# A change to a kernel

A Trainium2 kernel in raw Bass. Each change is traced through the code before it is run; then its result is given, and at the end why.

## The inputs

From the reference program:

~~~python
D_MODEL = 2048
BATCH = 1
SEQ = 256
DEPTH = 1
GRID_W = 64
CTX_LEN = 256
EPS = 1e-6
RWKV_HEADS = 16
RWKV_HEAD = 64
RWKV_DIM = RWKV_HEADS * RWKV_HEAD
DECAY_LORA = 96
AAA_LORA = 96
GATE_LORA = 256
N_DIR = 2
DECAY_SCALE = math.exp(-0.5)
LNX_EPS = 64e-5
MLA_HEADS = 16
Q_LORA = 512
KV_LORA = 512
QK_NOPE = 128
QK_ROPE = 64
V_HEAD = 128
ROPE_THETA = 10000.0
ATTN_SCALE = (QK_NOPE + QK_ROPE) ** -0.5
Q_BLOCK = 128
D_FF = 5632
CONV_W = 3
N_BRANCH = 2
RWKV_IN = 3 * RWKV_DIM + N_DIR * DECAY_LORA + N_DIR * AAA_LORA + GATE_LORA
MLA_IN = Q_LORA + KV_LORA + QK_ROPE
GATE_IN = N_BRANCH * D_MODEL
D_IN = RWKV_IN + MLA_IN + GATE_IN
RWKV_SPLITS = [RWKV_DIM, 2 * RWKV_DIM, 3 * RWKV_DIM,
               3 * RWKV_DIM + N_DIR * DECAY_LORA,
               3 * RWKV_DIM + N_DIR * (DECAY_LORA + AAA_LORA)]
DEPTH_2 = 2
D_MIX = D_MODEL
SSD_WIDTH = D_MIX // 2
SSD_HEAD_DIM = 64
SSD_HEADS = SSD_WIDTH // SSD_HEAD_DIM
SSD_GROUPS = 2
SSD_STATE = 128
SSD_CONV = 4
def setup_inputs(seed=0):
    out = dict(first_inputs(seed))
    for name, value in second_inputs(seed + 1).items():
        if name != "x":
            out[name + "_2"] = value
    return out
def setup_inputs(seed=0):
    import zlib
    import numpy as np
    out = dict(_drawn_inputs(seed))
    spreads = {}
    factors = {'norm_mix_pre': 4.386,
     'norm_mix_post': 7.419,
     'norm_ffn_pre': 6.316,
     'norm_ffn_post': 8.0,
     'rwkv_k_k': 6.653,
     'rwkv_k_a': 5.606,
     'rwkv_lnx_w': 8.0,
     'rwkv_lnx_b': 7.663,
     'mla_q_norm': 8.0,
     'mla_kv_norm': 8.0,
     'gate_b': 8.0,
     'ffn_conv_b': 8.0,
     'norm_w_2': 3.899,
     'ssd_conv_b_2': 4.838,
     'ssd_norm_w_2': 6.78,
     'cfm_conv_b_2': 8.0,
     'cfm_ln_w_2': 8.0,
     'cfm_ln_b_2': 8.0,
     'att_q_norm_w_2': 8.0,
     'att_k_norm_w_2': 8.0,
     'att_lambda_q1_2': 8.0,
     'att_lambda_k1_2': 8.0,
     'att_lambda_q2_2': 5.026,
     'att_lambda_k2_2': 3.764,
     'att_subln_w_2': 8.0,
     'ssd_d_2': 64.0}
    for name, (base, spread) in spreads.items():
        noise = np.random.default_rng([zlib.crc32(name.encode()), seed]).standard_normal(out[name].shape)
        drawn = base * np.exp(spread * noise) if base else spread * noise
        out[name] = __import__('jax').numpy.asarray(drawn.astype(out[name].dtype))
    for name, factor in factors.items():
        out[name] = (out[name] * factor).astype(out[name].dtype)
    return out
~~~

## The kernel

This version passes the check below. Parts that the changes do not touch are left out, as marked.

~~~python
import math
from contextlib import ExitStack, contextmanager
import numpy as np
import concourse.bass as bass
from concourse import mybir
F32 = mybir.dt.float32
ACT = mybir.ActivationFunctionType
ALU = mybir.AluOpType
AX = mybir.AxisListType.X
P = 128
T = 256
D = 2048
DC = D // P
EPS = 1e-6
R_DIM, R_HEADS, R_HEAD = 1024, 16, 64
RC = R_DIM // P
# ... lines 17 to 20 left out
ATTN_SCALE = (NOPE + ROPE) ** -0.5
FF = 5632
FB = FF // 512
FC = FF // P
DEPTH_2 = 2
S_HEADS, S_STATE = 16, 128
CFM_K = 31
A_HEADS = 4
SLOTS = 4
GATE_EARLY = 28
WK = 4
TILE = WK * 512
def _tiles(w):
    k, n = w.shape
    kp, npad = -(-k // 512) * 512, -(-n // 512) * 512
    if (kp, npad) != (k, n):
        wp = np.zeros((kp, npad), np.float32)
        wp[:k, :n] = w
        w = wp
    t = w.reshape(kp // 512, WK, P, npad // 512, 512).transpose(3, 0, 2, 1, 4)
    return t.reshape(-1, P, TILE)
def _columns(v):
    v = np.asarray(v)
    return v.reshape(-1, P).T
def _pack_weights(a):
# ... lines 46 to 51 left out
    for j in range(4):
        out += [_tiles(ada[:, D + 512 * j:D + 512 * (j + 1)]), _tiles(ada[:, 512 * j:512 * (j + 1)])]
    kv = lambda n: _tiles(w[:, R_DIM + 512 * n:R_DIM + 512 * (n + 1)])
    out += [kv(2), kv(1), _tiles(w[:, 0:R_DIM // 2]), kv(3), _tiles(w[:, o:o + 4 * DLORA])]
    out += [_tiles(w[:, r_in + Q_LORA:r_in + Q_LORA + KV_LORA]), _tiles(w[:, r_in:r_in + Q_LORA]), _tiles(w[:, R_DIM // 2:R_DIM])]
    uq = a['mla_w_uq'][0].reshape(Q_LORA, M_HEADS, NOPE + ROPE)
    ukv = a['mla_w_ukv'][0].reshape(KV_LORA, M_HEADS, NOPE + VH)
    for g in range(M_HEADS // 4):
        h = slice(4 * g, 4 * g + 4)
# ... lines 61 to 68 stand in the diff
        xbc, s = 1024, 1024 + 1536
        z, x, bc = w[:, :xbc], w[:, xbc:xbc + 1024], w[:, xbc + 1024:s]
# ... lines 71 to 76 stand in the diff
def _pack_gates(a):
    m_in = a['w_in'][0].shape[1] - 2 * D
    w = a['w_in'][0][0:D // 2, m_in:m_in + GATE_EARLY * P]
    return w.reshape(2, WK, P, GATE_EARLY, P).transpose(3, 0, 2, 1, 4).reshape(2 * GATE_EARLY, P, WK * P)
def _pack_front(a):
    o = 3 * R_DIM
    w = a['w_in'][0]
    r_in = o + 4 * DLORA + GLORA
    m_in = r_in + Q_LORA + KV_LORA + ROPE
    kpe = w[:, m_in - ROPE:m_in]
    first = _tiles(w[:, R_DIM:R_DIM + 512])
    second = _tiles(np.concatenate([w[:, o + 4 * DLORA:r_in], kpe, kpe], 1))
    return np.stack([first, second], 1).reshape(8, P, TILE)
POOL_CHUNKS = (0,)
ARENA = 43480
COLS = [('w0', 2 * RC), ('a0', 2 * RC), ('k_k', RC), ('k_a', RC), ('r_k', RC), ('lnx_w', RC), ('lnx_b', RC),
        ('mu_r', RC), ('mu_kv', 2 * RC), ('mu_wa', 4), ('mu_g', 2), ('b_ada', 96),
# ... lines 94 to 106 left out
def _pack_columns(a):
    pad = lambda v: np.concatenate([v, np.zeros((v.shape[0], P - v.shape[1]), np.float32)], 1).reshape(-1)
# ... lines 109 to 111 left out
    parts = {
        'w0': a['rwkv_w0'][0], 'a0': a['rwkv_a0'][0], 'k_k': a['rwkv_k_k'][0], 'k_a': a['rwkv_k_a'][0],
        'r_k': a['rwkv_r_k'][0], 'lnx_w': a['rwkv_lnx_w'][0], 'lnx_b': a['rwkv_lnx_b'][0],
        'mu_r': mu[:R_DIM], 'mu_kv': mu[R_DIM:o], 'mu_wa': pad(mu[o:o + 4 * DLORA].reshape(4, DLORA)),
# ... lines 116 to 119 left out
    return np.concatenate([_columns(np.asarray(parts[n]).reshape(-1)) for n, _ in COLS], 1)
# ... lines 121 to 184 left out
class Line:
    def __init__(self, sem):
        self.sem, self.count, self.turn = sem, {}, {}
    def _value(self, key):
        n = self.count.get(key, 0)
        if key in self.turn:
            i, per = self.turn[key]
            return i * per + n
        return n
    def up(self, eng, by=1):
        key = ('inc', id(eng))
        self.count[key] = self.count.get(key, 0) + by
        return by
    def now(self, eng):
        return self._value(('inc', id(eng)))
    def due(self, eng, by=1):
        key = ('wait', id(eng))
        self.count[key] = self.count.get(key, 0) + by
        return self._value(key)
@contextmanager
def turns(eng, n, per):
    with eng.Fori(0, n) as i:
        before = {}
        for line, k in per.items():
            for role in ('inc', 'wait'):
                key = (role, id(eng))
                before[line, key] = line.count.get(key, 0)
                line.turn[key] = (i, k)
        yield i
        for (line, key), was in before.items():
            moved = line.count.get(key, 0) - was
            assert moved in (0, per[line]), (line.sem, key, moved, per[line])
            if moved:
                line.count[key] = was + moved * n
            del line.turn[key]
def build_program(nc, A, out):
    ctx = ExitStack()
    with ctx:
        ring = ctx.enter_context(nc.sbuf_tensor("ring", [P, SLOTS, WK, 512], F32))
# ... lines 224 to 227 left out
        adac = ctx.enter_context(nc.sbuf_tensor("adac", [P, 96, 2], F32))
        small = ctx.enter_context(nc.sbuf_tensor("small", [P, 64], F32))
        arena = ctx.enter_context(nc.sbuf_tensor("arena", [P, ARENA], F32))
        ps = ctx.enter_context(nc.psum_tensor("ps", [P, 8, 512], F32))
        A = {**A, **{k: nc.dram_tensor(k, [P, DC * T], F32, kind="Internal").ap() for k in ("keep_h", "keep_o")},
# ... lines 233 to 235 left out
        V, S, G, M = nc.vector, nc.scalar, nc.gpsimd, nc.tensor
        def line(name):
            return Line(ctx.enter_context(nc.semaphore(name)))
        def view(off, *dims):
            n = int(np.prod(dims))
            assert off + n <= ARENA, (off, dims)
            v = arena[:, off:off + n]
            if len(dims) == 1:
                return v
            names = "abcde"[:len(dims)]
            return v.rearrange(f"p ({' '.join(names)}) -> p {' '.join(names)}",
                               **{x: d for x, d in zip(names, dims)})
# ... lines 248 to 255 left out
        def K(name, i=0, n=1):
            at = COL[name][0]
            return col[:, at + i:at + i + n]
        def spread(c, *shape):
            return c.unsqueeze(len(c.shape)).to_broadcast([P, *shape])
        def over(m, n, *shape):
            return m.unsqueeze(1).to_broadcast([P, n, *shape])
        dve_step, act_step, pool_step = line("dve_step"), line("act_step"), line("pool_step")
        stage_end = line("stage_end")
        stages = [0]
        filled = [line(f"slot_filled_{s}") for s in range(SLOTS)]
        slot_left = line("tile_left")
        tile_at = [0]
# ... lines 269 to 298 left out
        def per_tiles(n):
            assert n % SLOTS == 0
            return {slot_left: n, **{f: 16 * n // SLOTS for f in filled}}
        def take_tile(pe):
            s = tile_at[0] % SLOTS
            tile_at[0] += 1
            pe.wait_ge(filled[s].sem, filled[s].due(pe, 16))
            return s
        def took(pe, n, k):
            tile_at[0] += n * (k - 1)
        class Banks:
# ... lines 310 to 312 left out
            def per(self, k=1):
                return {x: k for x in self.full + self.free}
        def column_block(pe, b, half, ktiles, moving, subs=((0, 128), (128, 128), (256, 128), (384, 128)), extra=None,
# ... lines 316 to 319 left out
            for kt in range(ktiles):
                if kt < len(before):
                    before[kt]()
                slot = take_tile(pe)
# ... lines 324 to 346 left out
        def rms(X, chunks, width, feats, sq, rstd, bank=0):
            step = max(1, chunks // 4)
# ... lines 349 to 375 left out
        rr = view(16384, RC, T)
# ... lines 377 to 394 left out
        def load_small(a):
            first = 2 * P + 2
# ... lines 397 to 415 left out
        def front_pe(p):
            p.wait_ge(c_ready.sem, 1)
            def ada_tile(g, kt):
                slot = take_tile(p)
# ... lines 420 to 508 left out
        def front_dve(v):
# ... lines 510 to 518 left out
            def step(ins):
                ins.then_inc(dve_step.sem, dve_step.up(v))
                v.wait_ge(dve_step.sem, dve_step.now(v))
# ... lines 522 to 544 left out
            def columns(g, at):
                v.wait_ge(col_mm.sem, g + 1)
                bias = K('b_ada', at, 4).unsqueeze(2).to_broadcast([P, 4, 2])
# ... lines 548 to 576 left out
        def shift(eng, step, X, parts, segs, mu, tmp):
            E = eng
            X, tmp = X[0:parts], tmp[0:parts]
# ... lines 580 to 611 left out
        def late_sums(v, first, last):
            for n in range(first, last):
                s, b, kt = n % LATE_SLOTS, n // 4, n % 4
                v.wait_ge(late_in[s].sem, late_in[s].due(v, 16))
                for k in range(WK):
# ... lines 617 to 619 left out
                    else:
                        v.wait_ge(late_summed.sem, late_summed.now(v))
                        ins = V.scalar_tensor_tensor(part[:, b], late[:, s, k], c, part[:, b], ALU.mult, ALU.add)
# ... lines 623 to 784 left out
        def mla_pe(p):
            slot_of = {}
            def unit(g, u):
# ... lines 788 to 792 left out
                bank = unit_bank(u)
# ... lines 794 to 799 left out
                first = u in ("qr", "qn0", "kn0", "v0")
                if first:
                    slot_of[u[0:2]] = take_tile(p)
                slot = slot_of[u[0] + u[1]] if u[0] != "v" else slot_of["v0"]
# ... lines 804 to 855 left out
            def values(g, h):
                n, bank = 4 * g + h, out_bank(g, h)
# ... lines 858 to 899 left out
        def mla_act(a):
# ... lines 901 to 904 left out
            def exps(g, h):
                b0 = score_banks(g, h)
                a.wait_ge(s_max.sem, 4 * g + h + 1)
                for qt in range(2):
                    ins = S.activation(pr[:, h % 2, qt], ps[:, b0 + qt, :], ACT.Exp,
                                       bias=mx[:, h % 2, 2 + qt:3 + qt], scale=ATTN_SCALE,
# ... lines 911 to 936 left out
        def mla_dve(v):
            def unit_move(g, u):
                b, bank = g % 2, unit_bank(u)
# ... lines 940 to 1015 left out
        HF = 4
        JOBS = 8
        y_acc, k_acc = view(0, RC, T), view(2048, RC, T)
        upw = view(4096, 2, 2, R_DIM)
        RB = 20992
# ... lines 1021 to 1053 left out
        ev = {n: x.sem for n, x in L.items()}
        up_in, rw_zero, ring_free, v_kept = line("up_in"), line("rw_zero"), line("ring_free"), line("v_kept")
        STEPS, LATER = ("z5", "x5", "x5", "z6"), ("fin", "fin", "u", "u")
        GATE_GROUPS = [(0, 4, ("own",) * 4, "own"), (0, 5, ("own",) * 4, "own")]
# ... lines 1058 to 1099 left out
        def rw_sp(sp, first_tiles):
            scr, scr_y, scr_t = A['pack'], A['pack_y'], A['pack_t']
            def load_gates(i):
                for k in range(4):
                    if i > 0:
                        sp.wait_ge(piece_mm.sem, 4 * i - 3 + k)
                    src, dst = A['gates'][4 * i + k], gate_slot(i, k)
                    if len(dst.shape) == 4:
                        src, dst = src.rearrange("p (a c) -> p a c", a=2), dst.rearrange("p a b c -> p a (b c)")
                    else:
                        dst = dst.rearrange("p k n -> p (k n)")
# ... lines 1111 to 1115 left out
            def gates_before(n):
# ... lines 1117 to 1125 left out
                first = gates_by(n, "own") + gates_by(n, "fin") if n > 0 else gates_by(0, "own")[1:]
# ... lines 1127 to 1176 left out
        def rw_pe(p):
            vtok = lambda n, x, h: kv[:, RC + n % 2 * HF + h % 4,
                                      n // 4 * T + x * P + h // 4 * 64:n // 4 * T + x * P + h // 4 * 64 + 64]
            def values():
                p.wait_ge(rw_zero.sem, 3)
                for g in range(8):
                    bank = 1 + g % 7
# ... lines 1184 to 1307 left out
            def gate_pieces(n, spot):
                for i in gates_of(n):
                    bank, spots = GATE_GROUPS[i][1:3]
# ... lines 1311 to 1455 left out
            for n in range(JOBS):
                more = n + 1 < JOBS
# ... lines 1458 to 1492 left out
        def rw_act(a):
# ... lines 1494 to 1506 left out
            def decays(n):
# ... lines 1508 to 1510 left out
                for x in range(2):
                    t = slice(x * P, (x + 1) * P)
                    first, last = (0, P) if direction(n, x) == 0 else (P, 0)
# ... lines 1514 to 1521 left out
            def key_rates(n):
                s, hf, q, i, b = job(n)
                a.wait_ge(ev['a_in'], n + 1)
                for c in range(HF):
                    f = hf * HF + c
                    ins = S.activation(KT[:, b, c], BT[:, b, c], ACT.Identity, scale=K('k_a', f),
                                       bias=one_less[:, f:f + 1])
# ... lines 1529 to 1596 left out
            for n in range(JOBS):
                more = n + 1 < JOBS
# ... lines 1599 to 1634 left out
        def rw_dve(v):
            def step(ins):
                ins.then_inc(dve_step.sem, dve_step.up(v))
                v.wait_ge(dve_step.sem, dve_step.now(v))
# ... lines 1639 to 1650 left out
            def own_keys(q, b0):
                v.wait_ge(ev['kkb_mm'], q + 1)
                for c in range(RC):
                    ins = V.scalar_tensor_tensor(kk_of[q][:, c], kv[:, c, q * T:(q + 1) * T], K('k_k', c),
# ... lines 1655 to 1690 left out
                v.sem_inc(ev['kt_ready'], 1)
# ... lines 1692 to 1718 left out
            def substitute(n, rows):
# ... lines 1720 to 1722 left out
                for j in rows:
# ... lines 1724 to 1729 left out
                    ins = V.tensor_tensor(pk[:, 0:j, j + 1:32], pk[:, 0:j, j + 1:32], t, ALU.add)
# ... lines 1731 to 1747 left out
                    V.tensor_tensor(st, st, spread(fr[:, b, x], HF, 64), ALU.mult).then_inc(ev['s_in'], 1)
                v.wait_ge(ev['s_in'], 2 * n + 2)
            def outputs(n):
                s, hf, q, i, b = job(n)
                y = [y_acc[:, hf * HF:hf * HF + HF, x * P:(x + 1) * P] for x in range(2)]
                bank = lambda k: ps[:, k, :].rearrange("p (c t) -> p c t", c=HF)
                for x in range(2 if i == 1 else 0):
                    v.wait_ge(ev['sr_mm'], 2 * (n - 4) + x + 1)
                    V.tensor_tensor(y[x], y[x], bank(4 + x), ALU.add).then_inc(ev['sr_in'], 1)
                for x in range(2):
                    v.wait_ge(ev['sr_in'], 2 * (n - 4) + 2)
                    v.wait_ge(ev['y_mm'], 2 * (n - 4) + x + 1)
                    V.tensor_tensor(y[x], y[x], bank(2 + x), ALU.add).then_inc(ev['y_in'], 1)
# ... lines 1761 to 1770 left out
            for n in range(JOBS):
                more = n + 1 < JOBS
# ... lines 1773 to 1789 left out
        po = {n: after_front(f"post_{n}") for n in (
# ... lines 1791 to 1795 left out
        bon = view(10240, RC, T)
# ... lines 1797 to 1806 left out
        def merge_pe(p):
# ... lines 1808 to 1815 left out
            def bonuses():
                p.wait_ge(hx_late_in.sem, 16)
                p.wait_ge(po['centred'].sem, 1)
                p.wait_ge(po['bonus'].sem, 1)
                by_head(bon, po['bonus_mm'])
            def variances():
                p.wait_ge(po['squares'].sem, 1)
                p.wait_ge(po['bonus_in'].sem, 1)
# ... lines 1824 to 1826 left out
                mm.then_inc(po['var_mm'].sem, 1)
            def roots():
                p.wait_ge(po['inv_in'].sem, 1)
                for c in range(RC):
                    mm = M.matmul(ps[:, c // 2, c % 2 * T:(c % 2 + 1) * T], headT[:, c], rs16, start=True, stop=True)
                mm.then_inc(po['rs_mm'].sem, 1)
            def gate_products():
                p.wait_ge(po['gls'].sem, 1)
                p.wait_ge(g2_in.sem, 16)
                p.wait_ge(po['scaled'].sem, 1)
# ... lines 1837 to 1840 left out
                mm.then_inc(po['gate_mm'].sem, 1)
            p.wait_ge(ev['sr_in'], 8)
            p.sem_inc(bm.free[1].sem, bm.free[1].up(p))
            column_block(p, bm, 1, 4, lambda kc: gate_h_late[:, kc] if kc < RC else hx_late[:, kc - RC],
# ... lines 1845 to 1853 left out
            p.wait_ge(po['yr_in'].sem, 1)
# ... lines 1855 to 1859 left out
        def merge_act(a):
            def sigmoids(b, src):
                for c in range(4):
                    ins = S.activation(gp[:, 4 * b + c], src(c), ACT.Sigmoid, bias=K('gate_b', 4 * b + c))
                ins.then_inc(gate_in.sem, 1)
            S.activation(gl[:], gl[:], ACT.Sigmoid).then_inc(po['gls'].sem, 1)
            a.wait_ge(ev['y_mm'], 8)
            a.dma_start(vx, A['keep_v'].rearrange("p (c t) -> p c t", c=RC)).then_inc(vx_in.sem, 16)
# ... lines 1868 to 1871 left out
            a.wait_ge(po['centred'].sem, 1)
            S.activation(ysq[:], yc[:], ACT.Square).then_inc(po['squares'].sem, 1)
            a.wait_ge(po['bonus_in'].sem, 1)
            for c in range(RC):
                ins = S.activation(bon[:, c], bon[:, c], ACT.Identity, bias=K('lnx_b', c))
            ins.then_inc(po['biased'].sem, 1)
            a.wait_ge(po['var_in'].sem, 1)
            S.activation(rs16, rs16, ACT.Sqrt).then_inc(po['root'].sem, 1)
            a.wait_ge(bm.full[1].sem, 1)
            sigmoids(EARLY_BLOCKS, lambda c: ps[:, 4 + c, 0:T])
            a.wait_ge(gate_in.sem, 1)
            a.sem_inc(bm.free[1].sem, bm.free[1].up(a))
            a.wait_ge(po['rs_mm'].sem, 1)
            a.dma_start(gp[:, 16:GATE_EARLY].rearrange("p c t -> p (c t)"), A['keep_g'][:, 16 * T:GATE_EARLY * T])\
                .then_inc(parts_in[1].sem, 16)
            for b in range(EARLY_BLOCKS):
                a.wait_ge(gate_sum.sem, b + 1)
# ... lines 1889 to 1899 stand in the diff
                full[h] += 1
                v.wait_ge(bm.full[h].sem, full[h])
                return ps[:, 4 * h:4 * h + 4, 0:T]
            def gates(b):
                h = GATE_HALF[b]
                kept = gp[:, 4 * b:4 * b + 4]
                v.wait_ge(parts_in[b // 4].sem, 16)
# ... lines 1907 to 1912 stand in the diff
            v.wait_ge(vx_in.sem, 16)
            V.scalar_tensor_tensor(as4(bon), all4(0), 0.5, as4(vx), ALU.mult, ALU.mult).then_inc(po['bonus_in'].sem, 1)
            v.wait_ge(po['var_mm'].sem, 1)
            V.tensor_scalar(rs16, ps[64:80, 0, 0:T], 1.0 / R_HEAD, LNX_EPS, ALU.mult, ALU.add).then_inc(po['var_in'].sem, 1)
            v.wait_ge(po['root'].sem, 1)
            V.reciprocal(rs16, rs16).then_inc(po['inv_in'].sem, 1)
            v.wait_ge(po['rs_mm'].sem, 1)
            v.wait_ge(po['centred'].sem, 1)
            for c in range(RC):
                ins = V.scalar_tensor_tensor(yc[:, c], ps[:, c // 2, c % 2 * T:(c % 2 + 1) * T], K('lnx_w', c), yc[:, c],
                                             ALU.mult, ALU.mult)
            ins.then_inc(po['scaled'].sem, 1)
            v.wait_ge(po['scaled'].sem, 1)
            v.wait_ge(po['biased'].sem, 1)
            V.tensor_tensor(yc[:], yc[:], bon[:], ALU.add).then_inc(dve_step.sem, dve_step.up(v))
            v.wait_ge(dve_step.sem, dve_step.now(v))
            gates(0)
            v.wait_ge(po['gate_mm'].sem, 1)
            V.tensor_tensor(as4(yR), as4(yc), all4(0), ALU.mult).then_inc(po['yr_in'].sem, 1)
            v.wait_ge(po['yr_in'].sem, 1)
# ... lines 1933 to 1949 left out
        def again(name):
            return Line(spent_left.pop())
# ... lines 1952 to 1956 left out
        def pairs(p, n, ktiles, moving, banks=None):
            banks = banks or win
            with turns(p, n, {**per_tiles(2 * ktiles), **banks.per()}):
                for h in range(2):
                    column_block(p, banks, h, ktiles, moving)
            took(p, 2 * ktiles, n)
        xT, oM, hs = view(0, DC, T), view(4096, DC, T), view(16384, DC, T + 1)
        oS, rsx, rs2 = view(8192, DC, T), view(12288, T), view(12800, T)
# ... lines 1965 to 1970 left out
        bw, bf = Banks("out", again), Banks("ffn", again)
        def wait(eng, name, n=1):
            eng.wait_ge(nb[name].sem, nb[name].due(eng, n))
        def root_table(a):
            S.activation(warm, K('gate_b', 0, 2), ACT.Square).then_inc(act_step.sem, act_step.up(a))
            a.wait_ge(act_step.sem, act_step.now(a))
            S.activation(warm, warm, ACT.Sqrt).then_inc(act_step.sem, act_step.up(a))
        def out_pe(p, ktiles, moving, before, second=None, squares=4):
# ... lines 1979 to 1982 left out
            wait(p, "acc")
            for c in range(4):
                M.matmul(ps[:, 0, 0:T], C('ones'), sq4[:, 0, c], start=(c == 0), stop=False)
            wait(p, "sq", squares)
# ... lines 1987 to 1990 left out
        def out_act(a):
            for b in range(4):
                a.wait_ge(bw.full[b % 2].sem, bw.full[b % 2].due(a))
# ... lines 1994 to 1997 left out
            wait(a, "var")
            S.activation(rsx, rsx, ACT.Sqrt).then_inc(nb["root"].sem, nb["root"].up(a))
        def out_dve(v, into):
            for b in range(4):
                h = b % 2
                v.wait_ge(bw.full[h].sem, bw.full[h].due(v))
                wait(v, "sq")
# ... lines 2005 to 2015 left out
        def variance(v, r, src):
            wait(v, "sum")
            V.tensor_scalar(r, src, 1.0 / D, EPS, ALU.mult, ALU.add).then_inc(nb["var"].sem, nb["var"].up(v))
            v.wait_ge(nb["var"].sem, nb["var"].now(v))
            wait(v, "root")
            V.reciprocal(r, r).then_inc(dve_step.sem, dve_step.up(v))
            v.wait_ge(dve_step.sem, dve_step.now(v))
        def add_to_x(v):
            for g in range(4):
                o, x = oM[:, 4 * g:4 * g + 4], xT[:, 4 * g:4 * g + 4]
                V.tensor_tensor(o, o, over(rsx, 4, T), ALU.mult).then_inc(dve_step.sem, dve_step.up(v))
                v.wait_ge(dve_step.sem, dve_step.now(v))
                V.tensor_tensor(x, x, o, ALU.add).then_inc(nb["x_new"].sem, nb["x_new"].up(v))
        def x_squares(a):
            for g in range(4):
                wait(a, "x_new")
# ... lines 2032 to 2036 left out
        def wout_act(a):
            a.wait_ge(cleared.sem, 1)
            a.dma_start(view(0, DC * T), A['x']).then_inc(x_back.sem, x_back.up(a, 16))
            wait(a, "coefs")
            a.wait_ge(x_back.sem, x_back.due(a, 16))
            for k in range(DC):
                ins = S.activation(hs[:, k, 0:T], xT[:, k], ACT.Copy, scale=cx2[:, k:k + 1])
            ins.then_inc(nb["xs"].sem, nb["xs"].up(a))
            out_act(a)
        def wout_dve(v):
# ... lines 2047 to 2049 left out
            V.tensor_tensor(cg, adac[:, 32:48, 1], K('mix_post', 0, DC), ALU.mult).then_inc(dve_step.sem, dve_step.up(v))
            V.tensor_tensor(cd, adac[:, 80:96, 1], K('ffn_post', 0, DC), ALU.mult).then_inc(dve_step.sem, dve_step.up(v))
            V.scalar_tensor_tensor(cx2, adac[:, 64:80, 1], 1.0, K('ffn_pre', 0, DC), ALU.add, ALU.mult)\
                .then_inc(dve_step.sem, dve_step.up(v))
            V.tensor_copy(hs[:, :, T:T + 1], adac[:, 48:64, 1:2]).then_inc(dve_step.sem, dve_step.up(v))
# ... lines 2055 to 2058 left out
            out_dve(v, ((oM, cg), (oS, cgx)))
            v.wait_ge(x_back.sem, x_back.due(v, 16))
            wait(v, "xs")
            for g in range(4):
                o, x = oS[:, 4 * g:4 * g + 4], hs[:, 4 * g:4 * g + 4, 0:T]
                V.tensor_tensor(o, o, over(rsx, 4, T), ALU.mult).then_inc(dve_step.sem, dve_step.up(v))
                v.wait_ge(dve_step.sem, dve_step.now(v))
                V.tensor_tensor(x, x, o, ALU.add).then_inc(nb["h2"].sem, nb["h2"].up(v))
        gv = view(RB, FC, T)
# ... lines 2068 to 2073 stand in the diff
            wait(p, "ff_acc")
            p.wait_ge(bf.free[1].sem, 1)
            for c in range(4):
# ... lines 2077 to 2083 stand in the diff
                   + [lambda: p.wait_ge(gv_in.sem, gv_in.due(p))],
                   second=lambda: p.wait_ge(bf.free[1].sem, bf.free[1].due(p)), squares=8)
        def ffn_act(a):
# ... lines 2087 to 2098 stand in the diff
                for h in range(2):
                    v.sem_inc(b.free[h].sem, b.free[h].up(v))
            add_to_x(v)
            for b in range(4):
                wait(v, "sq")
                if b:
                    V.tensor_tensor(sq4[:, 0], sq4[:, 0], sq4[:, b], ALU.add).then_inc(dve_step.sem, dve_step.up(v))
# ... lines 2106 to 2139 stand in the diff
            at = COL2[name][0]
            return col2[:, l, at + i:at + i + n]
        hB, yv = view(4096, DC, T), view(4096, DC, T)
        pj = view(8192, 48, T)
        qk = pj[:, 20:28]
        xc = view(20480, 12, T)
        cu, cc = view(23552, 4, T), view(24576, 4, T)
        vT = view(25600, 2, 512)
        xdt = view(26624, 2, S_HEADS, 64)
        zdt, adt, dtv, av, acs = (view(28672 + 32 * n, 2, S_HEADS) for n in range(5))
# ... lines 2150 to 2161 left out
        N = {n: again(f"b2_{n}") for n in (
            "dt_mm z_in expd lnd dt_in a_in acs_mm acs_in v_mm v_in xs_mm xdt_in cb_mm cb_in "
            "conv silu glu_s glu taps taps_pool ea "
            "bc_mm diff dec dmul y_mm y_out out_mm out_in").split()}
        def norm2_pe(p, l):
            groups = range(4) if l == 0 else (0, 3)
            for g in groups:
                if l == 0:
                    wait(p, "sq")
                elif g == 0:
                    wait(p, "acc")
                else:
                    wait(p, "sq", 4)
# ... lines 2175 to 2177 left out
        def norm2_act(a, l):
            x_squares(a)
            wait(a, "var")
            S.activation(rsx, rsx, ACT.Sqrt).then_inc(nb["root"].sem, nb["root"].up(a))
            for g in range(4):
                wait(a, "scaled")
# ... lines 2184 to 2186 left out
        def norm2_dve(v, l):
            if l == 0:
                wait(v, "sq", 4)
# ... lines 2190 to 2200 left out
        def mix_pe(p, l):
# ... lines 2202 to 2215 left out
            def mean():
                p.wait_ge(N['taps'].sem, N['taps'].due(p))
# ... lines 2218 to 2222 left out
            def chunkwise(bank, matrix, src, ready):
                p.wait_ge(ready.sem, ready.due(p))
                for c in range(4):
                    M.matmul(second(bank + c), C(matrix), src[:, c], start=True, stop=True)
            column_block(p, mb, 0, 4, lambda kc: hB[:, kc, :], before=[lambda: wait(p, "hb")] * 4)
# ... lines 2228 to 2263 left out
        def mix_act(a, l):
# ... lines 2265 to 2267 left out
            def drain_block(half, dst, extra=()):
                a.wait_ge(mb.full[half].sem, mb.full[half].due(a))
                for func, to, src in extra:
                    S.activation(to, src, func).then_inc(act_step.sem, act_step.up(a))
                S.copy(dst, ps[:, 4 * half:4 * half + 4, 0:T]).then_inc(act_step.sem, act_step.up(a))
                a.wait_ge(act_step.sem, act_step.now(a))
                a.sem_inc(mb.free[half].sem, mb.free[half].up(a))
# ... lines 2275 to 2351 left out
        def mix_dve(v, l):
# ... lines 2353 to 2357 left out
            bias = over(K2(l, 'dt_b', 0, 16), 2, S_HEADS)
# ... lines 2359 to 2376 left out
            v.sem_inc(N['taps'].sem, N['taps'].up(v))
            for n, c in enumerate(XORD):
# ... lines 2379 to 2381 left out
                src, dst = pj[:, 8 + n], xc[:, c]
# ... lines 2383 to 2385 left out
                for j in range(1, 4):
                    ins = V.scalar_tensor_tensor(dst[:, j:T], src[:, 0:T - j], K2(l, 's_conv_w', 12 * (3 - j) + c),
                                                 dst[:, j:T], ALU.mult, ALU.add)
                    ready = N['conv'] if j == 3 else dve_step
# ... lines 2390 to 2560 left out
        def att_act(a):
            def exps(h):
                a.wait_ge(at['s_max'].sem, at['s_max'].due(a))
                b = h % 2
                for c in range(2):
                    for qt, (lo, hi) in enumerate(((0, P), (P, P + T))):
                        n = 2 * c + qt
                        ins = S.activation(sa[:, b, c, lo:hi], sa[:, b, c, lo:hi], ACT.Exp,
                                           bias=small[:, 16 * b + 4 + n:16 * b + 5 + n], scale=1.0 / 8,
                                           accum_out=small[:, 16 * b + 8 + n:16 * b + 9 + n])
                ins.then_inc(at['s_exp'].sem, at['s_exp'].up(a))
            def turn(h):
                a.wait_ge(at['t_mm'].sem, at['t_mm'].due(a))
                S.copy(wT[:, h % 2], ps[:, 4 + h % 2, 0:384]).then_inc(at['t_in'].sem, at['t_in'].up(a))
# ... lines 2575 to 2585 left out
        def att_dve(v, l):
# ... lines 2587 to 2611 left out
            def mix(h):
# ... lines 2613 to 2620 left out
                for qt, (lo, hi) in enumerate(((0, P), (P, P + T))):
# ... lines 2622 to 2625 left out
                    ins = V.scalar_tensor_tensor(wt[:, b, lo:hi], sa[:, b, 0, lo:hi], r[:, qt:qt + 1],
                                                 sa[:, b, 1, lo:hi], ALU.mult, ALU.subtract)
                    ready = at['w_in'] if qt else dve_step
                    ins.then_inc(ready.sem, ready.up(v))
                    v.wait_ge(ready.sem, ready.now(v))
# ... lines 2631 to 2667 left out
        def out2_dve(v, l):
            for b in range(4):
                h = b % 2
                v.wait_ge(bo.full[h].sem, bo.full[h].due(v))
# ... lines 2672 to 2675 left out
                if l == 0:
                    wait(v, "sq") if b < 3 else None
# ... lines 2678 to 2682 left out
            if l == 0:
                wait(v, "sq")
        stored = again("stored")
        def store_act(a):
            for b in range(4):
                wait(a, "x_new")
# ... lines 2689 to 2696 left out
        def _(pe):
# ... lines 2698 to 2701 left out
            assert tile_at[0] == BEFORE_RWKV
# ... lines 2703 to 2740 left out
                norm2_dve(dve, l)
                mix_dve(dve, l)
                ssd_dve(dve, l)
                att_dve(dve, l)
                out2_dve(dve, l)
        @block.gpsimd
        def _(pool):
            win_pool(pool)
            clear(pool, front_spent)
# ... lines 2750 to 2756 stand in the diff
def _inputs(a):
    a = {k: np.asarray(v) for k, v in a.items()}
    fm = lambda x: x.reshape(T, DC, P).transpose(2, 1, 0).reshape(P, DC * T)
    up = lambda w, w0: np.concatenate([w.transpose(1, 0, 2).reshape(DLORA, 2 * R_DIM), w0.reshape(1, 2 * R_DIM), np.zeros((15, 2 * R_DIM), np.float32)], 0)
    head_rows = (2 * np.arange(8)[None, :, None] + np.arange(P)[None, None, :] // 64 == np.arange(16)[:, None, None])
    return {
        'weights': _pack_weights(a), 'constants': _constants(), 'columns': _pack_columns(a),
        'columns_2': np.stack([_pack_columns_2(a, l) for l in range(DEPTH_2)], 1),
        'dt_w': np.stack([a['w_in_2'][l][:, 2560:2576].reshape(DC, P, S_HEADS).transpose(1, 0, 2)
                          for l in range(DEPTH_2)], 1),
        'x': fm(a['x'][0]), 'ctx': fm(a['ctx'][0]),
        'c': np.stack([a['c_ctx'].reshape(DC, P).T, a['c'][0].reshape(DC, P).T], 2).reshape(P, 2 * DC),
        'front': _pack_front(a),
        'gates': _pack_gates(a),
        'ada_late': _tiles(a['w_ada'][0][:, 2 * D:]),
        'lora_up': np.concatenate([up(a['rwkv_w2'][0], a['rwkv_w0'][0]), up(a['rwkv_a2'][0], a['rwkv_a0'][0])], 1),
        'head_rows': head_rows.astype(np.float32).reshape(16, 8 * P),
        'gate_up': a['rwkv_g2'][0].reshape(2, P, R_DIM).transpose(1, 0, 2).reshape(P, 2 * R_DIM),
    }
def kernel(**inputs):
# ... lines 2777 to 2784 left out
    y = r.results[0]["out_x"].reshape(P, DC, T)
    return np.ascontiguousarray(y.transpose(2, 1, 0)).reshape(1, T, D)
~~~

## The check

Each version is built for the chip and then run in the instruction-level simulator with its race detector on. The run must end, and the outputs must be finite and agree with the reference within bounds. A version can fail by a data race, a semaphore race, a deadlock, NaN or inf, wrong values, a read of memory that it has not written, or a refusal by the build. The simulator fills memory that was never written with NaN and refuses most reads of bytes that still belong to an earlier tile.

## Change 1, to the kernel above

~~~diff
--- before.py
+++ after.py
@@ -61,8 +61,10 @@
         out += [_tiles(x.reshape(512, -1)) for x in
                 (uq[:, h, NOPE:], uq[:, h, :NOPE], ukv[:, h, :NOPE], ukv[:, h, NOPE:])]
     out += [_gate_tiles(w[:, m_in:]), _tiles(a['w_mla_proj'][0]), _tiles(a['w_rwkv_proj'][0]), _tiles(a['w_out'][0])]
-    gate, val = _tiles(a['ffn_w_gate'][0]), _tiles(a['ffn_w_val'][0])
-    out += [np.stack([gate.reshape(FB, 4, P, TILE), val.reshape(FB, 4, P, TILE)], 1).reshape(-1, P, TILE)]
+    gate, val = a['ffn_w_gate'][0], a['ffn_w_val'][0]
+    out += [_tiles(gate[:, 0:512]), _tiles(val[:, 0:512])]
+    gate, val = _chunk_tiles(gate[:, 512:]), _chunk_tiles(val[:, 512:])
+    out += [np.stack([gate.reshape(FB - 1, 4, P, TILE), val.reshape(FB - 1, 4, P, TILE)], 1).reshape(-1, P, TILE)]
     out += [_tiles(a['ffn_w_down'][0])]
     for l in range(DEPTH_2):
         w = a['w_in_2'][l]
@@ -71,6 +73,8 @@
         ca, cg, cz, q, k, v, az = (w[:, s + S_HEADS + 512 * n:s + S_HEADS + 512 * (n + 1)] for n in range(7))
         out += [_tiles(np.concatenate([ca, cg, bc, x, k, q, v, z, cz, az], 1)), _tiles(a['w_out_2'][l])]
     return np.concatenate(out, 0)
+def _chunk_tiles(w):
+    return w.reshape(DC, P, -1, P).transpose(2, 1, 0, 3).reshape(-1, P, TILE)
 def _gate_tiles(w):
     t = _tiles(w).reshape(2 * D // 512, D // 512, P, TILE)
     return np.concatenate([t[GATE_EARLY // 4:].reshape(-1, P, TILE), t[0:GATE_EARLY // 4, 2:4].reshape(-1, P, TILE)], 0)
@@ -1889,11 +1893,6 @@
                 sigmoids(b, lambda c: gp[:, 4 * b + c])
             a.wait_ge(po['yr_in'].sem, 1)
             a.sem_inc(left.sem, 1)
-        def merge_pool(g):
-            g.wait_ge(ev['kt_ready'], JOBS)
-            G.tensor_tensor(bon[:], rr[:], k_acc[:], ALU.mult).then_inc(pool_step.sem, pool_step.up(g))
-            g.wait_ge(pool_step.sem, pool_step.now(g))
-            G.tensor_tensor(bon[:], bon[:], spread(K('r_k', 0, RC), RC, T), ALU.mult).then_inc(po['bonus'].sem, 1)
         def merge_dve(v):
             full = [0, 1]
             def block(h):
@@ -1907,6 +1906,9 @@
                 V.tensor_tensor(kept, block(h), kept, ALU.add).then_inc(gate_sum.sem, 1)
                 v.wait_ge(gate_sum.sem, b + 1)
                 v.sem_inc(bm.free[h].sem, bm.free[h].up(v))
+            V.tensor_tensor(bon[:], rr[:], k_acc[:], ALU.mult).then_inc(dve_step.sem, dve_step.up(v))
+            v.wait_ge(dve_step.sem, dve_step.now(v))
+            V.tensor_tensor(bon[:], bon[:], spread(K('r_k', 0, RC), RC, T), ALU.mult).then_inc(po['bonus'].sem, 1)
             v.wait_ge(po['mean_mm'].sem, 1)
             V.scalar_tensor_tensor(as4(yc), all4(0), -1.0 / R_HEAD, as4(y_acc), ALU.mult, ALU.add).then_inc(po['centred'].sem, 1)
             v.wait_ge(po['bonus_mm'].sem, 1)
@@ -2068,6 +2070,38 @@
         F0 = RB + FC * T
         u, cv, ct, ge = (view(F0 + 1024 * n, 4, T) for n in range(4))
         conv_ready, gelu_ready, gv_in = again("ff_conv"), again("ff_gelu"), again("gv_in")
+        HD = DC // 2
+        h2 = view(8192, DC, T)
+        T1, T2, T3, T4 = view(13312, HD, P), view(14336, HD, P), view(15360, HD, P), view(40448, HD, P)
+        S_SET = [view(4096, 4, HD, P), view(36352, 4, HD, P)]
+        p1 = view(13056, 2, P)
+        h2_scaled, h2_in, t_in4 = again("h2_scaled"), again("h2_in"), again("t_in4")
+        s_in, p1_in = again("s_in"), again("p1_in")
+        PAIRS = 4
+        ff_first = [0]
+        def quadrants(slot):
+            w = ring[:, slot].rearrange("p k (a n) -> p (k a) n", n=P)
+            return w[:, 0:HD], w[:, HD:DC]
+        def pair_pe(p, half):
+            p.wait_ge(bf.free[half].sem, bf.free[half].due(p))
+            X, Y = ps[:, 4 * half], ps[:, 4 * half + 1]
+            S1, S2, S3, S4 = (S_SET[half][:, n] for n in range(4))
+            def product(o, w, x):
+                for k in range(HD):
+                    mm = M.matmul(o, w[:, k], x(k), start=(k == 0), stop=(k == HD - 1))
+                    if k == 0:
+                        first = mm
+                return first, mm
+            A11, A12 = quadrants(take_tile(p))
+            product(X[:, 0:P], A11, lambda k: h2[:, k, 0:P])[0].then_inc(slot_left.sem, slot_left.up(p))
+            product(X[:, P:2 * P], A12, lambda k: h2[:, HD + k, 0:P])
+            A21, A22 = quadrants(take_tile(p))
+            product(Y[:, 3 * P:4 * P], A22, lambda k: T4[:, k])
+            p.wait_ge(s_in.sem, s_in.due(p))
+            product(Y[:, 0:P], S1, lambda k: T1[:, k])[0].then_inc(slot_left.sem, slot_left.up(p))
+            product(Y[:, P:2 * P], S3, lambda k: T3[:, k])
+            product(X[:, 2 * P:3 * P], S2, lambda k: T2[:, k])
+            product(X[:, 3 * P:4 * P], S4, lambda k: h2[:, HD + k, P:T])[1].then_inc(bf.full[half].sem, bf.full[half].up(p))
         def ffn_pe(p):
             moving = lambda kc: hs[:, kc, :]
             column_block(p, bf, 0, 4, moving, before=[lambda: wait(p, "h2")] * 4)
@@ -2077,7 +2111,14 @@
                 mm = M.matmul(ps[:, 7, 0:T], C('ones'), sq4[:, 0, c], start=(c == 0), stop=(c == 3))
             mm.then_inc(nb["sum"].sem, nb["sum"].up(p))
             column_block(p, bf, 1, 4, moving, last_bank=lambda: wait(p, "var", 2))
-            pairs(p, FB - 1, 4, moving, bf)
+            p.wait_ge(t_in4.sem, 1)
+            ff_first[0] = tile_at[0] % SLOTS
+            for f in filled:
+                f.count['wait', id(V)] = f.count['wait', id(p)]
+            with turns(p, FB - 1, {**per_tiles(2 * PAIRS), **bf.per(2), s_in: PAIRS}):
+                for j in range(PAIRS):
+                    pair_pe(p, j % 2)
+            took(p, 2 * PAIRS, FB - 1)
             p.wait_ge(bf.free[0].sem, bf.free[0].due(p))
             out_pe(p, FB, lambda kc: gv[:, kc, :],
                    [lambda: p.wait_ge(gv_in.sem, gv_in.due(p, FB - 1))] + [lambda: None] * (FB - 2)
@@ -2087,12 +2128,29 @@
             x_squares(a)
             wait(a, "var")
             S.activation(rs2, rs2, ACT.Sqrt).then_inc(nb["root"].sem, nb["root"].up(a))
-            with turns(a, FB, {conv_ready: 1, gelu_ready: 1}) as i:
+            def gelus(i):
                 a.wait_ge(conv_ready.sem, conv_ready.due(a))
                 for s in range(4):
                     ins = S.activation(ge[:, s], cv[:, s], ACT.Gelu_apprx_tanh,
                                        bias=K('conv_b', 0, FC)[:, bass.ds(i * 4 + s, 1)])
                 ins.then_inc(gelu_ready.sem, gelu_ready.up(a))
+            def first_product(half):
+                a.wait_ge(bf.full[half].sem, bf.full[half].due(a))
+                S.copy(p1[:, half], ps[:, 4 * half, 0:P]).then_inc(p1_in.sem, p1_in.up(a))
+            for c in range(DC):
+                if c % 4 == 0:
+                    a.wait_ge(h2_scaled.sem, c // 4 + 1)
+                ins = S.activation(h2[:, c], h2[:, c], ACT.Identity, bias=adac[:, 48 + c, 1:2])
+            ins.then_inc(h2_in.sem, 1)
+            gelus(0)
+            for h in range(2):
+                bf.full[h].due(a)
+            with turns(a, FB - 1, {conv_ready: 1, gelu_ready: 1, p1_in: PAIRS, bf.full[0]: 2, bf.full[1]: 2}) as i:
+                first_product(0)
+                first_product(1)
+                gelus(i + 1)
+                first_product(0)
+                first_product(1)
             out_act(a)
         def ffn_dve(v):
             for b in (bf, bw):
@@ -2106,34 +2164,74 @@
                     v.wait_ge(dve_step.sem, dve_step.now(v))
             v.sem_inc(nb["ff_acc"].sem, nb["ff_acc"].up(v))
             variance(v, rs2, ps[:, 7, 0:T])
-            with turns(v, FB, {**bf.per(), conv_ready: 1, gelu_ready: 1, gv_in: 1, dve_step: 6}) as i:
+            def step(ins, ready=dve_step):
+                ins.then_inc(ready.sem, ready.up(v))
+                v.wait_ge(ready.sem, ready.now(v))
+            def taps(i):
                 tap = lambda j: K('conv_w', j * FC, FC)[:, bass.ds(i * 4, 4)].unsqueeze(2).to_broadcast([P, 4, T])
-                shift_of = lambda b: ps[:, b:b + 4, T:T + 1].to_broadcast([P, 4, T])
-                v.wait_ge(bf.full[0].sem, bf.full[0].due(v))
-                V.tensor_tensor(u[:], ps[:, 0:4, 0:T], over(rs2, 4, T), ALU.mult).then_inc(dve_step.sem, dve_step.up(v))
+                V.tensor_tensor(cv[:], u[:], tap(1), ALU.mult).then_inc(dve_step.sem, dve_step.up(v))
+                step(V.tensor_tensor(ct[:], u[:], tap(0), ALU.mult))
+                step(V.tensor_tensor(cv[:, :, 1:T], cv[:, :, 1:T], ct[:, :, 0:T - 1], ALU.add))
+                step(V.tensor_tensor(ct[:], u[:], tap(2), ALU.mult))
+                step(V.tensor_tensor(cv[:, :, 0:T - 1], cv[:, :, 0:T - 1], ct[:, :, 1:T], ALU.add), conv_ready)
+            def gated(i):
+                v.wait_ge(gelu_ready.sem, gelu_ready.due(v))
+                step(V.tensor_tensor(gv[:, bass.ds(i * 4, 4), :], ge[:], ct[:], ALU.mult), gv_in)
+            def whole(dst, half):
+                shift = ps[:, 4 * half:4 * half + 4, T:T + 1].to_broadcast([P, 4, T])
+                v.wait_ge(bf.full[half].sem, bf.full[half].due(v))
+                step(V.tensor_tensor(dst[:], ps[:, 4 * half:4 * half + 4, 0:T], over(rs2, 4, T), ALU.mult))
+                step(V.tensor_tensor(dst[:], dst[:], shift, ALU.add), bf.free[half])
+            def weight_sums(half):
+                a, b = ((ff_first[0] + 2 * half + n) % SLOTS for n in range(2))
+                for slot in (a, b):
+                    v.wait_ge(filled[slot].sem, filled[slot].due(V, 16))
+                (A11, A12), (A21, A22) = quadrants(a), quadrants(b)
+                S1, S2, S3, S4 = (S_SET[half][:, n] for n in range(4))
+                V.tensor_tensor(S1, A21, A22, ALU.add).then_inc(dve_step.sem, dve_step.up(v))
+                step(V.tensor_tensor(S3, A11, A21, ALU.subtract))
+                step(V.tensor_tensor(S2, S1, A11, ALU.subtract))
+                V.tensor_tensor(S4, A12, S2, ALU.subtract).then_inc(s_in.sem, s_in.up(v))
+            def quarters(dst, n, half):
+                q = dst.rearrange("p c (h t) -> p (c h) t", h=2)[:, 4 * n:4 * n + 4]
+                two = lambda x: x.unsqueeze(1).to_broadcast([P, 2, P])
+                bank = lambda k: ps[:, 4 * half + k, 0:4 * P].rearrange("p (n t) -> p n t", n=4)
+                v.wait_ge(p1_in.sem, p1_in.due(v))
+                step(V.tensor_tensor(q[:, 0:4:3], two(p1[:, half]), bank(0)[:, 1:3], ALU.add))
+                step(V.tensor_tensor(q[:, 1:3], two(q[:, 3]), bank(1)[:, 0:2], ALU.add))
+                V.tensor_tensor(q[:, 3], q[:, 2], bank(1)[:, 0], ALU.add).then_inc(dve_step.sem, dve_step.up(v))
                 v.wait_ge(dve_step.sem, dve_step.now(v))
-                V.tensor_tensor(u[:], u[:], shift_of(0), ALU.add).then_inc(bf.free[0].sem, bf.free[0].up(v))
-                v.wait_ge(bf.free[0].sem, bf.free[0].now(v))
-                V.tensor_tensor(cv[:], u[:], tap(1), ALU.mult).then_inc(dve_step.sem, dve_step.up(v))
-                v.wait_ge(dve_step.sem, dve_step.now(v))
-                V.tensor_tensor(ct[:], u[:], tap(0), ALU.mult).then_inc(dve_step.sem, dve_step.up(v))
-                v.wait_ge(dve_step.sem, dve_step.now(v))
-                V.tensor_tensor(cv[:, :, 1:T], cv[:, :, 1:T], ct[:, :, 0:T - 1], ALU.add)\
-                    .then_inc(dve_step.sem, dve_step.up(v))
-                v.wait_ge(dve_step.sem, dve_step.now(v))
-                V.tensor_tensor(ct[:], u[:], tap(2), ALU.mult).then_inc(dve_step.sem, dve_step.up(v))
-                v.wait_ge(dve_step.sem, dve_step.now(v))
-                V.tensor_tensor(cv[:, :, 0:T - 1], cv[:, :, 0:T - 1], ct[:, :, 1:T], ALU.add)\
-                    .then_inc(conv_ready.sem, conv_ready.up(v))
-                v.wait_ge(conv_ready.sem, conv_ready.now(v))
-                v.wait_ge(bf.full[1].sem, bf.full[1].due(v))
-                V.tensor_tensor(ct[:], ps[:, 4:8, 0:T], over(rs2, 4, T), ALU.mult).then_inc(dve_step.sem, dve_step.up(v))
-                v.wait_ge(dve_step.sem, dve_step.now(v))
-                V.tensor_tensor(ct[:], ct[:], shift_of(4), ALU.add).then_inc(bf.free[1].sem, bf.free[1].up(v))
-                v.wait_ge(bf.free[1].sem, bf.free[1].now(v))
-                v.wait_ge(gelu_ready.sem, gelu_ready.due(v))
-                V.tensor_tensor(gv[:, bass.ds(i * 4, 4), :], ge[:], ct[:], ALU.mult).then_inc(gv_in.sem, gv_in.up(v))
-                v.wait_ge(gv_in.sem, gv_in.now(v))
+                step(V.tensor_tensor(q[:, 1:3], q[:, 1:3], ps[:, 4 * half:4 * half + 2, 3 * P:4 * P], ALU.add), bf.free[half])
+            for g in range(4):
+                V.tensor_tensor(h2[:, 4 * g:4 * g + 4], hs[:, 4 * g:4 * g + 4, 0:T], over(rs2, 4, T), ALU.mult)\
+                    .then_inc(h2_scaled.sem, h2_scaled.up(v))
+            whole(u, 0)
+            taps(0)
+            v.wait_ge(h2_in.sem, 1)
+            B11, B12, B21, B22 = (h2[:, HD * k:HD * k + HD, P * t:P * t + P] for k in range(2) for t in range(2))
+            V.tensor_tensor(T1, B12, B11, ALU.subtract).then_inc(dve_step.sem, dve_step.up(v))
+            step(V.tensor_tensor(T3, B22, B12, ALU.subtract))
+            step(V.tensor_tensor(T2, B22, T1, ALU.subtract))
+            V.tensor_tensor(T4, B21, T2, ALU.subtract).then_inc(t_in4.sem, 1)
+            weight_sums(0)
+            whole(ct, 1)
+            gated(0)
+            def turn(i, more):
+                weight_sums(1)
+                quarters(u, 0, 0)
+                weight_sums(0)
+                quarters(u, 1, 1)
+                taps(i)
+                weight_sums(1)
+                quarters(ct, 0, 0)
+                if more:
+                    weight_sums(0)
+                quarters(ct, 1, 1)
+                gated(i)
+            with turns(v, FB - 2, {bf.free[0]: 2, bf.free[1]: 2, conv_ready: 1, gelu_ready: 1, gv_in: 1, s_in: PAIRS,
+                                   p1_in: PAIRS, dve_step: PAIRS * 3 + PAIRS * 3 + 4}) as i:
+                turn(i + 1, True)
+            turn(FB - 1, False)
             out_dve(v, ((oM, cd),))
             add_to_x(v)
         def K2(l, name, i=0, n=1):
@@ -2750,7 +2848,6 @@
             end_stage(pool)
             end_stage(pool)
             rw_pool(pool)
-            merge_pool(pool)
             clear_pool(pool)
             for l in range(DEPTH_2):
                 mix_pool(pool, l)
~~~

### Trace

1. Hunks in order.
 - `_pack_weights`: the first gate and value blocks keep `_tiles`; the other 40 chunks of each use `_chunk_tiles`, stacked as 4 gate tiles then 4 value tiles.
 - `_chunk_tiles` is new: one tile per 128 output columns.
 - `merge_pool` and its call go; its two products move to the head of `merge_dve` (`bon`, `rr`, `k_acc`, `dve_step`, `po['bonus']`).
 - New arena views `h2`, `T1`..`T4`, `S_SET`, `p1`; new lines; `quadrants` and `pair_pe` (banks 0, 1, 4, 5; `s_in`, `slot_left`, `bf`).
 - `ffn_pe`: the pair loop replaces `pairs`.
 - `ffn_act`: finishes `h2` with the bias, copies the first product, runs the GELU of block 0 ahead of the loop and that of block i + 1 in trip i.
 - `ffn_dve`: `weight_sums` reads ring slots on the Vector engine; `quarters`, `turn` and the loop are rewritten.

2. Packing. `w.reshape(DC, P, -1, P).transpose(2, 1, 0, 3)` gives [chunk, P, 16, 128], and 16*128 = 2048 = TILE. 5632-512 = 5120 columns are 40 chunks = (FB-1)*4. One trip uses 8 tiles, two per pair: pairs 0 and 1 are gate, 2 and 3 value. `quadrants` splits k chunks 0..7 from 8..15, so A11, A12 belong to the first chunk and A21, A22 to the second. This agrees with `turn`: two `quarters(u, ...)`, then two `quarters(ct, ...)`.

3. Is the algebra right? X holds P1=A11·B11, P2=A12·B21, P6=S2·T2, P3=S4·B22. Y holds P5=S1·T1, P7=S3·T3, and in its last quarter A22·T4 with T4=B21-T2.
 `quarters`: q0=P1+P2, q3=P1+P6; then q1=q3+P5, q2=q3+P7; then q3=q2+P5; then q1+=P3 and q2+=A22·T4. These are C11, C12, C21, C22. The slice `0:4:3` names 0 and 3. Each add has at most one PSUM input. `h2 = hs*rs2 + adac[48+c,1]` is the same affine form the old code applied after the product. The values are right if the operands are.

4. PSUM groups. Each `product` starts and stops before the next one in its bank; the Trainium skill's PSUM page says a `first_mm` clears bits, not data, so closed groups survive. X and Y interleave across two banks, never with two open groups in one. ACT reads X only after `bf.full`, raised on the pair's last matmul, and matmuls complete in order. DVE reads after `p1_in`, raised by that ACT copy. No collision follows from these lines.

5. Counts.
 - `bf.free`: one initial increment, one from `whole`, 18 in the loop, 2 in the last turn: 22 per half. PE waits through 21 in the pairs, and 22 afterwards. Equal.
 - `bf.full[h]`: 1 + 20 = 21; ACT skips one with `due(a)` and waits 2..21.
 - `s_in`: 1 + 9*4 + 3 = 40, against PE's 10*4.
 - `p1_in`: 40 on both sides. `gv_in`: 1+9+1 = 11.
 - `dve_step` per trip: 4*3 + 4*3 + 4 = 28, as declared.

6. Space. `h2` 8192..12288, `rsx` from 12288, `rs2` 12800..13056, `p1` to 13312, T1..T3 to 16384, `hs` 16384..20496, `gv` 20992..32256, `u`..`ge` to 36352, `S_SET[1]` to 40448, T4 to 41472, below ARENA 43480. `S_SET[0]` lies over `oM` (4096..8192), which `add_to_x` has consumed on DVE before `weight_sums(0)`, and `out_dve` writes it only after the last `quarters`. `h2` lies over `oS`, last read earlier on the same engine. Views in the omitted lines 1965 to 1970 cannot be placed.

7. Bonus hunk. The removed wait is `ev['kt_ready'] >= JOBS`; `v.sem_inc(ev['kt_ready'], 1)` is DVE's own. DVE now forms `bon` after its own recurrent stage, with a `dve_step` wait between the two products. Whether `rw_pool` has late use of those bytes lies in omitted lines; nothing printed shows a fault.

8. Are slots freed too early under DVE's reads? `slot_left` rises on the first A11 matmul (releasing the previous pair's second tile) and on the first S1 matmul, which waits on `s_in`. `s_in` rises on S4, after DVE's reads of both tiles (S1, S3 and S2 are waited on, S4 is the last reader). So refilling waits for DVE's reads. The opposite direction remains: does DVE wait for the fill?

9. `weight_sums` does `v.wait_ge(filled[slot].sem, filled[slot].due(V, 16))`. `due` returns `i * per + n` only if the key is in `self.turn`. `turns` sets `line.turn[key]` only for lines in its dictionary. DVE's dictionary is `bf.free[0]`, `bf.free[1]`, `conv_ready`, `gelu_ready`, `gv_in`, `s_in`, `p1_in`, `dve_step`. No `filled` line is in it. PE's loop has them through `per_tiles(2 * PAIRS)`, under `id(p)`, deleted at exit. So whether or not V and v are one object, DVE's value is a Python constant.

10. By hand, with c the PE count copied by `f.count['wait', id(V)] = f.count['wait', id(p)]`. The `weight_sums(0)` ahead of the loop waits c+16 on slots a, b. Trip 0: pair 1 waits c+16 on the other two slots, pair 2 c+32 on a, b, pair 3 c+32, pair 4 c+48. All right. Trip 1 needs pair 5 at c+48 but is emitted as c+16; pair 6 needs c+64 and has c+32. In trip 8 pair 33 still waits c+16. The last turn, outside the loop, uses counts advanced by only one trip, so it is stale too. The assertion in `turns` cannot notice, since it checks only listed lines.

11. Does something else order pair 5's read behind its DMA? Before it, DVE has finished `quarters(ct, 1, 1)` of pair 3, thus PE's pair 3 is over. Pair 5 uses pair 3's two slots. Pair 3's second tile is released only by the first matmul of pair 4, and only then may the 1 MiB fill be issued. PE's own `take_tile` wait for pair 5 comes later and DVE does not depend on it. `gated(1)` waits on GELU, which follows `conv_ready`, not the fill. So DVE reads `ring` while the DMA into that slot may be pending or in flight, with no edge between them. The Trainium skill's DMA page says data has landed only at the full semaphore increment, and this wait passes on an old one.

12. Forecast. Algebra, sizes and other counts close. The unscaled `filled` wait leaves DVE's ring reads from the second loop trip on unordered with the DMA writes on every schedule. Wrong values could follow, but the race detector should meet the unordered accesses first. A hang is not expected, since the stale waits are too weak, not too strong.

Verdict before the run: it fails with a data race (chance of passing: 4 in 100).

### Result

The version failed with a data race.

~~~text
RaceCondition: Single-core race (core 0)
READ(ring) without proper synchronization with prior op WRITE(ring) that updates slot_filled_1 to 640, but this READ only waited on slot_filled_1 >= 624. The prior op is SDMA packets on HWDGE queue of SP (qSPDynamicHW) engines 0,1,2,3,4,5,6,7,8,9,10,11,12,13,14,15 (#431 on engine 0).
Prior Instruction I-579 :  SP DMACopy out=[dt.float32@ring_set+2048:[[8192, 128], [1, 2048]], R64[SP_bcreg0_lo:SP_bcreg0_hi]] in=[dt.float32@in_weights_set:R[SP_tmp_577][[2048, 128], [1, 2048]], R64[SP_bcreg0_lo:SP_bcreg0_hi]] queue=qSPDynamicHW mode=Copy oob_is_err=True cce_op=AluOpType.bypass single_packet=False ant_dge_precooked=True  update:S[slot_filled_1]+=16
Current Instruction I-14496 : DVE TensorTensor wait:S[slot_filled_1]>=608 out=[dt.float32@arena_set+36352:[[43480, 128], [1, 1024]]] in=[dt.float32@ring_set+2048:[[8192, 128], [1, 1024]], dt.float32@ring_set+3072:[[8192, 128], [1, 1024]]] op=AluOpType.add  update:S[dve_step]++1
~~~

## Trying a fix

Steps 9 to 11 found this. The emitted wait is `slot_filled_1` >= 608 (c+16, c = 592); pair 3 had raised the satisfied count to 624; pair 5's DMA reaches 640 (c+48). The repair must scale DVE's `filled` counts by trip, under the loop engine's key.

~~~diff
--- before.py
+++ after.py
@@ -2183,8 +2183,10 @@
                 step(V.tensor_tensor(dst[:], ps[:, 4 * half:4 * half + 4, 0:T], over(rs2, 4, T), ALU.mult))
                 step(V.tensor_tensor(dst[:], dst[:], shift, ALU.add), bf.free[half])
+            for f in filled:
+                f.count['wait', id(v)] = f.count['wait', id(V)]
             def weight_sums(half):
                 a, b = ((ff_first[0] + 2 * half + n) % SLOTS for n in range(2))
                 for slot in (a, b):
-                    v.wait_ge(filled[slot].sem, filled[slot].due(V, 16))
+                    v.wait_ge(filled[slot].sem, filled[slot].due(v, 16))
                 (A11, A12), (A21, A22) = quadrants(a), quadrants(b)
                 S1, S2, S3, S4 = (S_SET[half][:, n] for n in range(4))
@@ -2230,5 +2232,6 @@
                 gated(i)
             with turns(v, FB - 2, {bf.free[0]: 2, bf.free[1]: 2, conv_ready: 1, gelu_ready: 1, gv_in: 1, s_in: PAIRS,
-                                   p1_in: PAIRS, dve_step: PAIRS * 3 + PAIRS * 3 + 4}) as i:
+                                   p1_in: PAIRS, dve_step: PAIRS * 3 + PAIRS * 3 + 4,
+                                   **{f: 8 * PAIRS for f in filled}}) as i:
                 turn(i + 1, True)
             turn(FB - 1, False)
~~~

Each slot is filled twice a trip, so 32 per trip matches four `weight_sums` calls; pair 5 then waits for 640, and the last turn starts from nine full trips. Copying the count to `id(v)` holds whether or not `v` is `V`. Each awaited refill is released by matmuls that need only earlier DVE work, so no deadlock is expected. The remaining risk is a hidden overlap of `p1` or `T1` with views in left-out lines. Chance of passing: 80 in 100.

The patched version passed the check.

The pass confirms that the per-trip count and the key `id(v)` order DVE's ring reads behind the fills, and that the overlap of `p1` or `T1` feared in the forecast does not fail this check; the patched version was not run on a chip. The patch cures the fault and gives up nothing of the change. No run tested the copy to `id(v)` alone, so its need is not proven. No other printed loop shows the slip.

## Why change 1 failed

The rule comes from `due` and `turns`: inside a hardware loop a wait grows by trip only if that engine's own `turns` lists the line. Before the change only PE waited for the ring, in `pairs` with `per_tiles`, and DVE did not read it here. A chip is exposed too: the Trainium skill's DMA page says that data has landed only at the full increment, so `S1` could be built from old or partial weights (not run).

The trace in hindsight. The cause was reached in steps 9 and 10 and its consequence in step 11. Recounted as well: 22 for `bf.free`, 40 for `s_in` and `p1_in`, 28 for `dve_step`, the arena offsets, and the eight-tile trip; all hold.

Step 8's reading of `slot_left` rests on the left-out fill code, and step 5's early `bf` waits on the left-out part of `column_block`; step 7 left `rw_pool` open. The patched version keeps the moved `bon` products, the algebra and the overlays, so within the simulator those doubts close. It settles nothing for the chip.

To carry over. When a second engine starts to wait on a semaphore inside a hardware loop, check that its own loop registers that line under the same engine key, and compute the wait for the second trip, not just the first.
